# Residual update of two column blocks after cross-attention moved from VectorE to ScalarE and GpSimd, with its semaphores and step order

A Trainium2 kernel in raw Bass, reviewed for correctness before it was run.

## The reference

~~~python
import math
import jax
import jax.numpy as jnp
from jax import lax
import numpy as np
D_MODEL = 2048
BATCH = 1
SEQ = 256
DEPTH = 2
CHUNK = 64
Q_BLOCK = 128
N_MEM = 256
MAX_OFFSET = 4096
H_A = 4
DK_A = 64
DV_A = 2 * DK_A
H_B = 6
D_B = 128
FORGET_BIAS_CENTRE = 2.0
H_C = 6
Q_LORA = 512
KV_LORA = 256
D_NOPE = 64
D_ROPE = 32
DV_C = 128
ROPE_THETA = 10000.0
D_MIX = H_A * DV_A + H_B * D_B + H_C * DV_C
SPLIT_SIZES = (H_A * 2 * DK_A, H_A * 2 * DK_A, H_A * DV_A,
               H_B * D_B, H_B * D_B, H_B * D_B, H_B,
               Q_LORA, KV_LORA, D_ROPE)
D_IN = 2 * H_A * 2 * DK_A + H_A * DV_A + 3 * H_B * D_B + H_B + Q_LORA + KV_LORA + D_ROPE
N_BUCKETS = 32
MAX_DISTANCE = 512
H_X = 4
D_X = 128
D_FF = 4096
CONV_W = 3
EPS = 1e-6
NEG_INF = -1e30
kernel_name = "hymba_style_diff_fox_mla_streaming_trunk"
def _split_points():
    pts, acc = [], 0
    for s in SPLIT_SIZES[:-1]:
        acc += s
        pts.append(acc)
    return pts
def rms(x):
    xf = x.astype(jnp.float32)
    return (xf * lax.rsqrt(jnp.mean(xf * xf, axis=-1, keepdims=True) + EPS)).astype(x.dtype)
def rmsnorm(x, g):
    return rms(x) * g.astype(x.dtype)
def rope_angles(positions, dtype):
    inv = ROPE_THETA ** (-jnp.arange(0, D_ROPE, 2, dtype=jnp.float32) / D_ROPE)
    ang = positions.astype(jnp.float32)[..., None] * inv
    return jnp.cos(ang).astype(dtype), jnp.sin(ang).astype(dtype)
def apply_rope(t, cos, sin):
    t1, t2 = t[..., :D_ROPE // 2], t[..., D_ROPE // 2:]
    return jnp.concatenate([t1 * cos - t2 * sin, t2 * cos + t1 * sin], axis=-1)
def t5_bucket(rel):
    half = N_BUCKETS // 2
    max_exact = half // 2
    ret = jnp.where(rel > 0, half, 0)
    n = jnp.abs(rel)
    nf = jnp.maximum(n, 1).astype(jnp.float32)
    large = max_exact + (jnp.log(nf / max_exact) / math.log(MAX_DISTANCE / max_exact)
                         * (half - max_exact)).astype(jnp.int32)
    large = jnp.minimum(large, half - 1)
    return ret + jnp.where(n < max_exact, n, large)
def to_blocks(t):
    b, s = t.shape[0], t.shape[1]
    t = t.reshape((b, s // Q_BLOCK, Q_BLOCK) + t.shape[2:])
    return jnp.moveaxis(t, 1, 0)
def from_blocks(t):
    t = jnp.moveaxis(t, 0, 1)
    return t.reshape((t.shape[0], t.shape[1] * t.shape[2]) + t.shape[3:])
def hybrid_mixer(h, positions, rel_bias, w_in, b_forget, lam, lam_init,
                 q_norm, kv_norm, w_uq, w_ukv, head_norm, w_out):
    B, S, _ = h.shape
    f32 = jnp.float32
    qa, ka, va, qb, kb, vb, fb, cq, ckv, kr = jnp.split(h @ w_in, _split_points(), axis=-1)
    qa = qa.reshape(B, S, H_A, 2, DK_A)
    ka = ka.reshape(B, S, H_A, 2, DK_A)
    va = va.reshape(B, S, H_A, DV_A)
    lam = lam.astype(f32)
    lam_val = jnp.exp(jnp.sum(lam[0] * lam[1])) - jnp.exp(jnp.sum(lam[2] * lam[3])) + lam_init
    qb = qb.reshape(B, S, H_B, D_B)
    kb = kb.reshape(B, S, H_B, D_B)
    vb = vb.reshape(B, S, H_B, D_B)
    log_f = jax.nn.log_sigmoid(fb.astype(f32) + b_forget.astype(f32))
    cum_f = jnp.cumsum(log_f, axis=1)
    cum_f_k = jnp.transpose(cum_f, (0, 2, 1))
    cq = rmsnorm(cq, q_norm)
    ckv = rmsnorm(ckv, kv_norm)
    qc = (cq @ w_uq).reshape(B, S, H_C, D_NOPE + D_ROPE)
    kvc = (ckv @ w_ukv).reshape(B, S, H_C, D_NOPE + DV_C)
    qn, qr = qc[..., :D_NOPE], qc[..., D_NOPE:]
    kn, vc = kvc[..., :D_NOPE], kvc[..., D_NOPE:]
    cos, sin = rope_angles(positions, h.dtype)
    qr = apply_rope(qr, cos[:, :, None], sin[:, :, None])
    kr = apply_rope(kr, cos, sin)
    k_idx = jnp.arange(S)
    def attend_block(args):
        blk, qa_b, qb_b, fq_b, qn_b, qr_b, pq_b = args
        q_idx = blk * Q_BLOCK + jnp.arange(Q_BLOCK)
        chunk_ok = (k_idx[None, :] // CHUNK) <= (q_idx[:, None] // CHUNK)
        frame_ok = k_idx[None, :] <= q_idx[:, None]
        bucket = t5_bucket(positions[:, None, :] - pq_b[:, :, None])
        bias = jnp.moveaxis(rel_bias[bucket], -1, 1)[:, :, None].astype(f32)
        s_a = jnp.einsum('bqhmd,bkhmd->bhmqk', qa_b, ka).astype(f32) * DK_A ** -0.5 + bias
        p_a = jax.nn.softmax(jnp.where(chunk_ok, s_a, NEG_INF), axis=-1)
        p_a = p_a[:, :, 0] - lam_val * p_a[:, :, 1]
        o_a = jnp.einsum('bhqk,bkhd->bqhd', p_a.astype(va.dtype), va)
        s_b = (jnp.einsum('bqhd,bkhd->bhqk', qb_b, kb).astype(f32) * D_B ** -0.5
               + jnp.transpose(fq_b, (0, 2, 1))[..., None] - cum_f_k[:, :, None, :])
        p_b = jax.nn.softmax(jnp.where(frame_ok, s_b, NEG_INF), axis=-1)
        o_b = jnp.einsum('bhqk,bkhd->bqhd', p_b.astype(vb.dtype), vb)
        s_c = (jnp.einsum('bqhd,bkhd->bhqk', qn_b, kn)
               + jnp.einsum('bqhr,bkr->bhqk', qr_b, kr)).astype(f32) * (D_NOPE + D_ROPE) ** -0.5
        p_c = jax.nn.softmax(jnp.where(chunk_ok, s_c, NEG_INF), axis=-1)
        o_c = jnp.einsum('bhqk,bkhd->bqhd', p_c.astype(vc.dtype), vc)
        return o_a, o_b, o_c
    n_blk = S // Q_BLOCK
    o_a, o_b, o_c = lax.map(attend_block, (jnp.arange(n_blk), to_blocks(qa), to_blocks(qb),
                                           to_blocks(cum_f), to_blocks(qn), to_blocks(qr),
                                           to_blocks(positions)))
    o_a = rms(from_blocks(o_a)) * (1.0 - lam_init)
    o_b = rms(from_blocks(o_b))
    o_c = rms(from_blocks(o_c))
    o = jnp.concatenate([o_a.reshape(B, S, -1), o_b.reshape(B, S, -1), o_c.reshape(B, S, -1)],
                        axis=-1) * head_norm.astype(h.dtype)
    return o @ w_out
def memory_xattn(h, mem_n, wq, wkv, wo):
    B, S, _ = h.shape
    q = (h @ wq).reshape(B, S, H_X, D_X)
    k, v = jnp.split(mem_n @ wkv, 2, axis=-1)
    k = k.reshape(B, N_MEM, H_X, D_X)
    v = v.reshape(B, N_MEM, H_X, D_X)
    s = jnp.einsum('bqhd,bkhd->bhqk', q, k).astype(jnp.float32) * D_X ** -0.5
    p = jax.nn.softmax(s, axis=-1)
    o = jnp.einsum('bhqk,bkhd->bqhd', p.astype(v.dtype), v).reshape(B, S, H_X * D_X)
    return o @ wo
def conv_ffn(h, w_up, conv_w, conv_b, w_down):
    S = h.shape[1]
    u = h @ w_up
    up = jnp.pad(u, ((0, 0), (CONV_W - 1, 0), (0, 0)))
    c = conv_b.astype(h.dtype)
    for tap in range(CONV_W):
        c = c + up[:, tap:tap + S] * conv_w[tap]
    gate, val = jnp.split(c, 2, axis=-1)
    return (jax.nn.gelu(gate, approximate=True) * val) @ w_down
def setup_inputs(seed: int = 0) -> dict:
    key = jax.random.key(seed)
    ks = jax.random.split(key, 22)
    f32 = jnp.float32
    def nrm(k, shape, scale):
        return jax.random.normal(k, shape, f32) * scale
    def gain(k, shape):
        return 1.0 + 0.05 * jax.random.normal(k, shape, f32)
    x = nrm(ks[0], (BATCH, SEQ, D_MODEL), 1.0)
    mem = nrm(ks[1], (BATCH, N_MEM, D_MODEL), 1.0)
    offset = jax.random.randint(ks[2], (BATCH, 1), 0, MAX_OFFSET, dtype=jnp.int32)
    positions = offset + jnp.arange(SEQ, dtype=jnp.int32)[None, :]
    rel_bias = nrm(ks[3], (N_BUCKETS, H_A), 0.5)
    w_in = nrm(ks[4], (DEPTH, D_MODEL, D_IN), D_MODEL ** -0.5)
    b_forget = FORGET_BIAS_CENTRE + 0.5 * jax.random.normal(ks[5], (DEPTH, H_B), f32)
    lam = nrm(ks[6], (DEPTH, 4, DK_A), 0.1)
    q_norm = gain(ks[7], (DEPTH, Q_LORA))
    kv_norm = gain(ks[8], (DEPTH, KV_LORA))
    w_uq = nrm(ks[9], (DEPTH, Q_LORA, H_C * (D_NOPE + D_ROPE)), Q_LORA ** -0.5)
    w_ukv = nrm(ks[10], (DEPTH, KV_LORA, H_C * (D_NOPE + DV_C)), KV_LORA ** -0.5)
    head_norm = gain(ks[11], (DEPTH, D_MIX))
    w_out = nrm(ks[12], (DEPTH, D_MIX, D_MODEL), D_MIX ** -0.5)
    norm_gains = gain(ks[13], (DEPTH, 6, D_MODEL))
    mem_norm = gain(ks[14], (DEPTH, D_MODEL))
    wq_x = nrm(ks[15], (DEPTH, D_MODEL, H_X * D_X), D_MODEL ** -0.5)
    wkv_x = nrm(ks[16], (DEPTH, D_MODEL, 2 * H_X * D_X), D_MODEL ** -0.5)
    wo_x = nrm(ks[17], (DEPTH, H_X * D_X, D_MODEL), (H_X * D_X) ** -0.5)
    w_up = nrm(ks[18], (DEPTH, D_MODEL, 2 * D_FF), D_MODEL ** -0.5)
    conv_w = nrm(ks[19], (DEPTH, CONV_W, 2 * D_FF), CONV_W ** -0.5)
    conv_b = nrm(ks[20], (DEPTH, 2 * D_FF), 0.02)
    w_down = nrm(ks[21], (DEPTH, D_FF, D_MODEL), D_FF ** -0.5)
    return {"x": x, "mem": mem, "positions": positions, "rel_bias": rel_bias,
            "w_in": w_in, "b_forget": b_forget, "lam": lam, "q_norm": q_norm,
            "kv_norm": kv_norm, "w_uq": w_uq, "w_ukv": w_ukv, "head_norm": head_norm,
            "w_out": w_out, "norm_gains": norm_gains, "mem_norm": mem_norm,
            "wq_x": wq_x, "wkv_x": wkv_x, "wo_x": wo_x, "w_up": w_up,
            "conv_w": conv_w, "conv_b": conv_b, "w_down": w_down}
def reference(x, mem, positions, rel_bias, w_in, b_forget, lam, q_norm, kv_norm, w_uq, w_ukv,
              head_norm, w_out, norm_gains, mem_norm, wq_x, wkv_x, wo_x, w_up, conv_w, conv_b,
              w_down):
    for i in range(DEPTH):
        g = norm_gains[i]
        lam_init = 0.8 - 0.6 * math.exp(-0.3 * i)
        h = rmsnorm(x, g[0])
        y = hybrid_mixer(h, positions, rel_bias, w_in[i], b_forget[i], lam[i], lam_init,
                         q_norm[i], kv_norm[i], w_uq[i], w_ukv[i], head_norm[i], w_out[i])
        x = x + rmsnorm(y, g[1])
        mem_n = rmsnorm(mem, mem_norm[i])
        h = rmsnorm(x, g[2])
        x = x + rmsnorm(memory_xattn(h, mem_n, wq_x[i], wkv_x[i], wo_x[i]), g[3])
        h = rmsnorm(x, g[4])
        x = x + rmsnorm(conv_ffn(h, w_up[i], conv_w[i], conv_b[i], w_down[i]), g[5])
    return x
_drawn_inputs = setup_inputs
def setup_inputs(seed=0):
    import zlib
    import numpy as np
    out = dict(_drawn_inputs(seed))
    spreads = {}
    factors = {'conv_b': 2.82}
    for name, (base, spread) in spreads.items():
        noise = np.random.default_rng([zlib.crc32(name.encode()), seed]).standard_normal(out[name].shape)
        drawn = base * np.exp(spread * noise) if base else spread * noise
        out[name] = jnp.asarray(drawn.astype(out[name].dtype))
    for name, factor in factors.items():
        out[name] = (out[name] * factor).astype(out[name].dtype)
    return out
~~~

## The kernel before

This version passed the check below.

Parts that the change does not touch are left out, as marked.

~~~python
from contextlib import ExitStack
import numpy as np
import concourse.bass as bass
from concourse import mybir
F32 = mybir.dt.float32
F32R = mybir.dt.float32r
BF16 = mybir.dt.bfloat16
I32 = mybir.dt.int32
ALU = mybir.AluOpType
ACT = mybir.ActivationFunctionType
AX = mybir.AxisListType.X
P = 128
D, SEQ, DEPTH = 2048, 256, 2
TB = SEQ // P
KC = D // P
H_A, DK_A, H_B, D_B, H_C = 4, 64, 6, 128, 6
Q_LORA, KV_LORA, D_NOPE, D_ROPE = 512, 256, 64, 32
D_FF, H_X, D_X, CHUNK = 4096, 4, 128, 64
DQ_C = D_NOPE + D_ROPE
EPS, NEG = 1e-6, -1e30
HEADS = H_A + H_B + H_C
HR = D_ROPE // 2
C_QA, C_KA, C_VA, C_QB, C_KB, C_VB = 0, 512, 1024, 1536, 2304, 3072
C_F, C_CQ, C_CKV = 3840, 3846, 4358
PW = 1024
RAW = 8
SPL = 4
W_IN_GROUPS = [
# ... lines 29 to 37 left out
N_IN = sum(g[2] for g in W_IN_GROUPS)
P_OUT = N_IN
P_MEMK = P_OUT + 32
P_WQ = P_MEMK + 8
P_MEMV = P_WQ + 8
P_WO = P_MEMV + 8
P_UP = P_WO + 8
UPG = 16
P_DOWN = P_UP + 8 * UPG
NPIECES = P_DOWN + 64
assert NPIECES % RAW == 0 and all(p % RAW == 0 for p in (P_OUT, P_MEMK, P_WQ, P_MEMV, P_WO, P_UP, P_DOWN))
G_OUT = len(W_IN_GROUPS)
G_MEMK, G_WQ, G_MEMV, G_WO, G_DOWN, NGROUPS = G_OUT + 4, G_OUT + 6, G_OUT + 8, G_OUT + 9, G_OUT + 13, G_OUT + 17
HEAD_ORDER = [10, 11, 12, 13, 14, 15, 4, 5, 6, 7, 8, 9, 0, 1, 2, 3]
OUT_HEAD = 6
OUT_ORDER = ([(0, j) for j in range(OUT_HEAD)] + [(1, j) for j in range(OUT_HEAD)]
# ... lines 54 to 56 left out
NCOL = CCONV + 16 * UPG
RBF, RINIT = 0, H_B
NROW = RINIT + 2
NEAR = [1, 2, 3, 4, 5, 6, 7, 8, 14, 23, 39, 64, 108, 182, 305]
EDGES = [-t + 1 for t in NEAR] + NEAR
EDGE_ROWS = 32
NEVER = -3.0e38
C_INV, C_EDGE, C_PLUS, C_MINUS, C_SEL, C_H1 = 0, D_ROPE // 2, D_ROPE // 2 + 1, D_ROPE // 2 + 5, D_ROPE // 2 + 9, D_ROPE // 2 + 25
C_FSGN = C_H1 + DEPTH * KC
C_FSUB, C_FLO, C_FA, C_FONE, C_FNEG, C_FPOS = [C_FSGN + 1 + i for i in range(5)] + [C_FSGN + 6 + H_B]
NCONST = C_FPOS + H_B
BIAS_ROUNDS = [(0, i, 4, P) for i in range(2)] + [(1, i, 2, SEQ) for i in range(4)]
RSQRT_BITS = float(0x5f3759df)
SQ_DB = float(np.float32(np.sqrt(D_B)))
HEAD_SEQ = [("C", h) for h in range(H_C)] + [("B", h) for h in range(H_B)] + [("A", h) for h in range(H_A)]
def jobs_of(n):
    return [(n, m) for m in range(2 if HEAD_SEQ[n][0] == "A" else 1)]
JOB = {}
for _n in range(HEADS):
    for _j in jobs_of(_n):
        JOB[_j] = len(JOB)
BATCHES = {H_A + H_B: (HEADS, H_C - 1), H_A: (H_A + H_B, H_C + H_B - 1), 0: (H_A, HEADS - 1)}
BUSY_START, BUSY_WO, BUSY_LAYER = 11, 20, 13
OUT_BLOCKS = ((0, 3), (3, 5), (5, 7), (7, 8))
FFN_TURN = [
    ("wo", 0, 0), ("wo", 1, 0), ("y_part", 1), ("wo", 0, 1), ("y_square", 1, 0), ("y_root", 1, 0), ("wo", 1, 1),
    ("upd_tile", 1, 0, 0), ("y_square", 1, 1), ("upd_tile", 1, 0, 1), ("turn", ("h3_0", 0)), ("y_last", 1, 0),
    ("high", ("h3_0", 0)), ("y_root", 1, 1), ("upd_tile", 1, 1, 0), ("low", ("h3_0", 0)), ("turn", ("h3_1", 0)),
    ("upd_tile", 1, 1, 1), ("high", ("h3_1", 0)), ("hi", P_UP + 2), ("turn", ("h3", 1)), ("low", ("h3_1", 0)),
    ("high", ("h3", 1)), ("hi", P_UP + 3), ("y_last", 1, 1), ("upd", 1, 2), ("mm", P_UP + 0), ("lo", P_UP + 1),
    ("turn", ("h3", 2)), ("high", ("h3", 2)), ("low", ("h3", 1)), ("upd", 1, 3), ("mm", P_UP + 1), ("turn", ("h3", 3)),
    ("high", ("h3", 3)), ("lo", P_UP + 2), ("hi", P_UP + 4), ("low", ("h3", 2)), ("lo", P_UP + 3),
    ("mm", P_UP + 2), ("hi", P_UP + 5), ("upd", 1, 4), ("turn", ("h3", 4)), ("x_stats", 2, 0), ("lo", P_UP + 4),
    ("upd", 1, 5), ("high", ("h3", 4)), ("low", ("h3", 3)), ("upd", 1, 6), ("hi", P_UP + 6), ("turn", ("h3", 5)),
    ("upd", 1, 7), ("low", ("h3", 4)), ("high", ("h3", 5)), ("mm", P_UP + 3), ("hi", P_UP + 7), ("x_part", 2),
    ("mm", P_UP + 4), ("lo", P_UP + 5), ("turn", ("h3", 6)), ("low", ("h3", 5)), ("x_stats", 2, 1),
    ("high", ("h3", 6)), ("turn", ("h3", 7)), ("hi", P_UP + 8), ("high", ("h3", 7)), ("mm", P_UP + 5),
    ("lo", P_UP + 6), ("x_rstd", 2), ("low", ("h3", 6)), ("low", ("h3", 7)), ("hi", P_UP + 9), ("lo", P_UP + 7),
    ("R", "h3"), ("mm", P_UP + 6), ("mm", P_UP + 7), ("hi", P_UP + 10), ("hi", P_UP + 11), ("lo", P_UP + 8),
    ("lo", P_UP + 9), ("lo", P_UP + 10), ("lo", P_UP + 11)]
LAYER_TURN = [
    ("down", -2, 0), ("down", -1, 0), ("down", -2, 1), ("y_part", 2), ("down", -1, 1), ("y_square", 2, 0),
    ("y_root", 2, 0), ("upd_tile", 2, 0, 0), ("hi", 2), ("turn", ("h1_0", 0)), ("high", ("h1_0", 0)),
    ("upd_tile", 2, 0, 1), ("lo", 2), ("y_square", 2, 1), ("low", ("h1_0", 0)), ("y_root", 2, 1),
    ("turn", ("h1_0", 1)), ("cq_tile", 0, 0), ("upd_tile", 2, 1, 0), ("upd_tile", 2, 1, 1), ("upd", 2, 2),
    ("turn", ("h1_1", 0)), ("high", ("h1_0", 1)), ("low", ("h1_0", 1)), ("upd", 2, 3), ("turn", ("h1_1", 1)),
    ("turn", ("h1", 2)), ("hi", 3), ("high", ("h1_1", 0)), ("cq_tile", 1, 0), ("high", ("h1_1", 1)),
    ("high", ("h1", 2)), ("turn", ("h1", 3)), ("low", ("h1_1", 0)), ("low", ("h1_1", 1)), ("high", ("h1", 3)),
    ("upd", 2, 4), ("cq_tile", 0, 1), ("upd", 2, 5), ("turn", ("h1", 4)), ("high", ("h1", 4)), ("turn", ("h1", 5)),
    ("low", ("h1", 2)), ("lo", 3), ("hi", 4), ("y_last", 2, 0), ("y_last", 2, 1), ("cq_tile", 1, 1), ("mm", 2),
    ("x_stats", 0, 0), ("upd", 2, 6), ("low", ("h1", 3)), ("upd", 2, 7), ("lo", 4), ("hi", 5), ("low", ("h1", 4)),
    ("turn", ("h1", 6)), ("x_part", 0), ("hi", 6), ("high", ("h1", 5)), ("low", ("h1", 5)), ("x_stats", 0, 1),
    ("mm", 3), ("turn", ("h1", 7)), ("lo", 5), ("mm", 4), ("lo", 6), ("hi", 7), ("high", ("h1", 6)),
    ("high", ("h1", 7)), ("low", ("h1", 6)), ("lo", 7), ("low", ("h1", 7)), ("hi", 8), ("mm", 5), ("mm", 6),
    ("params",), ("hi", 9), ("hi", 10), ("lo", 8), ("lo", 9), ("x_rstd", 0), ("mm", 7), ("lo", 10), ("hi", 11),
    ("lo", 11)]
def layer_steps(layer):
    after = {}
# ... lines 115 to 217 left out
LAST_BY_TILE = 16 - SPL
LAYER_STEPS = [layer_steps(layer) for layer in range(DEPTH)]
STEPS = LAYER_STEPS[-1]
# ... lines 221 to 231 left out
BANKED = ("latent_T", "latent_qk_T", "head_T", "O", "T", "forget_scan", "R", "h1", "h1_0", "h1_1", "h2", "h3", "h3_0", "h3_1",
# ... lines 233 to 244 left out
ITEM = {key: w for w, key in enumerate(bank_items())}
LAST_ITEMS = {(layer, b): max((w, key) for key, w in ITEM.items() if key[0] == layer and w % 4 == b)[1]
              for layer in range(DEPTH) for b in range(4)}
GROUP = {g[0]: i for i, g in enumerate(W_IN_GROUPS)}
GROUP_END = {}
# ... lines 250 to 261 left out
T_GROUPS = [i for i, g in enumerate(W_IN_GROUPS) if g[1] == "T"] + [G_MEMK, G_MEMK + 1, G_WQ, G_WQ + 1]
T_BEFORE = dict(zip(T_GROUPS, [None] + T_GROUPS))
LATENT_CHUNKS = [[0, 1], [2], [3], [4], [5]]
TSPLITTED = ("latent_T", "head_T", "h1", "h1_0", "h1_1", "h2", "h3", "h3_0", "h3_1", "XO")
TSPLIT = {key: n for n, key in enumerate(k for k in ITEM if k[1][0] in TSPLITTED)}
# ... lines 267 to 273 left out
def build(nc, stream, x_in, x_t_in, mem_in, mem_t_in, pos_in, consts_in, cols_in, rows_in, lam_in, gains_in, out):
    with ExitStack() as ctx:
        def sem(name):
            return ctx.enter_context(nc.semaphore(name))
        base = (nc.sbuf_base + 31) // 32 * 32
        K = 1024
# ... lines 280 to 290 left out
        BIG = 112 * K
# ... lines 292 to 337 left out
        SCR = 176 * K
# ... lines 339 to 397 left out
        ps = ctx.enter_context(nc.psum_tensor("ps", [P, 8, 512], F32))
# ... lines 399 to 408 left out
        tsplit_hi = sem("tsplit_hi")
        x_here = [sem(f"x_here{i}") for i in range(4)]
        x_ready = sem("x_ready")
        x_sq = sem("x_sq")
        mem_sq = sem("mem_sq")
        memv_first = sem("memv_first")
        vx_first = sem("vx_first")
        lat_sq = sem("lat_sq")
        rstx_ready = sem("rstx_ready")
        rstm_ready = sem("rstm_ready")
        y_sq = sem("y_sq")
        y_half = sem("y_half")
        down_first = sem("down_first")
        wo_first = sem("wo_first")
        x_tile0 = sem("x_tile0")
        out_ready = sem("out_ready")
        gain_here = sem("gain_here")
        par_here = sem("par_here")
        mem_here = sem("mem_here")
        mem_x_here = sem("mem_x_here")
        mem_hi = sem("mem_hi")
        mem_tile = sem("mem_tile")
        first_here = sem("first_here")
        ypart_ready = sem("ypart_ready")
        ydev_ready = sem("ydev_ready")
        xpart_ready = sem("xpart_ready")
        xdev_ready = sem("xdev_ready")
        pos_here = sem("pos_here")
        x_t_here = [sem(f"x_t_here{i}") for i in range(5)]
        x_t_hi = sem("x_t_hi")
        x_t_done = sem("x_t_done")
# ... lines 440 to 483 left out
        bias_put = sem("bias_put")
        bias_got = sem("bias_got")
        def acc_slot(l, g):
            return (l * NGROUPS + g) % 2
        def acc_read(l, g):
            return acc_free[acc_slot(l, g)], (l * NGROUPS + g) // 2 + 2
        def item_read(l, item):
            w = ITEM[(l, item)]
            return bank_free[w % 4], w // 4 + 2
        def item_done(l, item):
            return bank_done, ITEM[(l, item)] + 1
        def x_block(l, k, i):
            return x_ready, l * 24 + (8 + 8 * k + i + 1)
        def last_square(l, k, tb):
            return y_sq, l * 24 + (15 if k == 1 else 23) + tb
        def x_by_scalar(l, k):
            return 2 * l + k // 2 if k == 2 or (k == 0 and l > 0) else 0
        def last_group(k):
            return G_WO + 3 if k == 1 else G_DOWN + 3
        def pieces_used(l, p):
            return split_free, l * NPIECES + (SPL + p)
        def score_tile_slot(n):
            return JOB[(n, 0)] % 3
        def acc(l, g, b):
            return ps[:, 2 * acc_slot(l, g) + b, :]
        def bank(l, item):
            return ps[:, 4 + ITEM[(l, item)] % 4, :]
        def tsplit_job(item, layer):
            kind, i = item
            two = [2 * i, 2 * i + 1]
            if kind in ("h1", "h1_0", "h1_1"):
                at = C_H1 + layer * KC
                return h_t, two, [consts[:, at + c:at + c + 1] for c in two]
            if kind == "h2":
                return h2_t, two, [cols[:, CG2 + c:CG2 + c + 1] for c in two]
            if kind in ("h3", "h3_0", "h3_1"):
                return h_t, two, [cols[:, CG4 + c:CG4 + c + 1] for c in two]
            if kind == "mem_T":
# ... lines 522 to 528 left out
        bias_hbm0 = nc.dram_tensor("bias_hbm0", (4 * H_A, 4, 8 * P), F32, kind="Internal").ap()
        bias_hbm1 = nc.dram_tensor("bias_hbm1", (4 * H_A, 4, 8 * SEQ), F32, kind="Internal").ap()
# ... lines 531 to 571 left out
        def _(pe):
# ... lines 573 to 586 left out
            for l in range(DEPTH):
# ... lines 588 to 673 left out
                def up_piece(half, j, p, last_bank=None):
# ... lines 675 to 677 left out
                    for cc in range(2):
                        c = 2 * j + cc
                        for n0 in ((2, 0) if last_bank in (0, 1) else (0, 2)):
                            pair = (n0 + 1, n0) if last_bank == n0 else (n0, n0 + 1)
                            for nt in pair:
                                if nt == last_bank and cc == 0:
                                    pe.wait_ge(*item_read(l, ("R", "h3")))
                                pe.matmul(ps[:, 4 * half + nt, :], hi[:, cc, nt * P:(nt + 1) * P], h_t[:, c, :, :],
                                          start=(c == 0), stop=False, skip_group_check=True)
# ... lines 687 to 707 left out
                def piece(p):
# ... lines 709 to 748 left out
                    else:
                        j = p - P_UP
                        if j == 0:
                            pe.wait_ge(*acc_read(l, G_WO + 2))
                            pe.wait_ge(up_free[0], l * (UPG // 2) + 1)
                            tile_ready(("h3_0", 0))
                            tile_ready(("h3_1", 0))
                            up_first(p)
                        else:
                            tile_ready(("h3", j))
                            up_piece(0, j, p)
                def wo_tile(j, tb):
                    p = P_WO + 6 + j
                    if j == 0 and tb == 0:
                        take_acc(G_WO + 3)
                    take_piece(p)
                    tile_ready(("XO", 2 * j + 1))
                    mm = nat_mm(G_WO + 3, p % SPL, 0, xo_t, [2 * j, 2 * j + 1], 512, j == 0, j == 1, tbs=(tb,))
                    if tb == 1:
                        mm.then_inc(split_free, 1)
                    elif j == 1:
                        mm.then_inc(wo_first, 1)
                def down_tile(g, p, j, tb):
                    take_piece(p)
                    mm = nat_mm(g, p % SPL, 0, act_t, [2 * j, 2 * j + 1], 512, False, j == 15, tbs=(tb,))
                    if tb == 1:
                        mm.then_inc(split_free, 1)
                    elif j == 15:
                        mm.then_inc(down_first, 1)
                def x_tile(step):
                    kind, i = step
                    if kind == "h1":
                        pe.wait_ge(*x_block(l - 1, 2, i))
                    else:
                        pe.wait_ge(*x_block(l, {"h2": 0, "h3": 1}[kind], i))
                    x_transposes(take_bank(step), i)
                for step in LAYER_STEPS[l]:
                    kind = step[0]
                    if kind in ("high", "low"):
                        continue
                    if kind == "turn":
                        step = step[1]
                        kind = step[0]
                    if kind == "mm":
                        piece(step[1])
                    elif kind in ("h1", "h2", "h3"):
                        x_tile(step)
                    elif kind == "down":
                        down_tile(G_DOWN + 3 - NGROUPS, step[1], 16 + step[1], step[2])
                    elif kind == "wo":
                        wo_tile(*step[1:])
                    elif kind in ("h1_0", "h1_1", "h3_0", "h3_1"):
                        i, tb = step[1], int(kind[3])
                        b = take_bank(step)
                        if step == ("h3_1", 0):
                            keep_ident(b, BUSY_WO)
                        if tb == 0:
                            pe.wait_ge(x_tile0, l * 4 + i + (1 if kind == "h3_0" else -1))
                        elif kind == "h3_1":
                            pe.wait_ge(*x_block(l, 1, i))
                        else:
# ... lines 810 to 813 left out
                    elif kind == "cq_tile":
                        j, tb = step[1:]
                        if j == 0 and tb == 0:
                            take_acc(0)
                            keep_ident(acc(l, 0, 0), BUSY_LAYER)
# ... lines 819 to 987 left out
        def _(act):
            def split_hi(slot, rslot, landed_count, piece_count, width=PW):
                act.wait_ge(landed[rslot], landed_count)
                act.wait_ge(split_free, piece_count)
                act.activation(w_hi[:, slot, 0:width], raw[:, rslot, 0:width], ACT.Copy).then_inc(hi_ready, 1)
            act.dma_start(consts[:], consts_in).then_inc(first_here, 16)
            def hi_tile(dst, chunks, gains, b):
# ... lines 995 to 1005 left out
            def x_t_chunk(c):
                act.wait_ge(x_t_here[c // 2 if c < 4 else c // 4 + 1], 16)
                act.activation(h_t[:, c, 0, :], x_t[:, c, :], ACT.Copy, scale=tsplit_job(("h1", c // 2), 0)[2][c % 2]).then_inc(x_t_hi, 1)
            for p in range(SPL):
                if p > 1:
# ... lines 1011 to 1013 left out
                act.wait_ge(split_free, p + 1)
                act.activation(w_hi[:, p, 0:512], raw[:, p, 0:512], ACT.Copy).then_inc(half_hi, 1)
                if p < 2:
                    x_t_chunk(2 * p)
                act.activation(w_hi[:, p, 512:1024], raw[:, p, 512:1024], ACT.Copy).then_inc(hi_ready, 1)
                if p < 2:
                    x_t_chunk(2 * p + 1)
# ... lines 1021 to 1024 left out
            for l in range(DEPTH):
# ... lines 1026 to 1045 left out
                def x_stats(k, half):
                    if l == 0 and k == 0:
                        act.wait_ge(x_here[2 * half], 16)
                        act.wait_ge(x_here[2 * half + 1], 16)
                    act.wait_ge(x_ready, l * 24 + (4 + 4 * half + 8 * k))
                    if half == 1:
                        act.wait_ge(x_sq, l * 6 + (2 * k + 1))
# ... lines 1053 to 1062 left out
                def t_evac_lo(g):
                    group_done(g)
                    if T_BEFORE[g] is not None:
                        act.wait_ge(*acc_read(l, T_BEFORE[g]))
                    act.activation(t_lo[:], ps[:, 2 * acc_slot(l, g):2 * acc_slot(l, g) + 2, SEQ:2 * SEQ], ACT.Copy).then_inc(t_lo_ready, 1)
                def y_squares(g, yk):
                    group_done(g)
                    if yk > 0:
                        act.wait_ge(y_sq, l * 24 + 2 * yk)
                    for tb in range(TB):
                        if tb == 1:
                            act.wait_ge(y_half, l * 10 + yk + (1 if yk < 7 else 0))
                        act.activation(junk[:, 512 * tb:512 * tb + 512], acc(l, g, tb), ACT.Square,
                                       accum_out=ysq[:, tb, yk % 4:yk % 4 + 1]).then_inc(y_sq, 1)
                def y_square(layer, k, tb):
                    if tb == 1:
                        act.wait_ge(*pieces_used(layer, P_UP if k == 1 else NPIECES))
                    elif k == 1:
                        act.wait_ge(wo_first, layer + 1)
# ... lines 1082 to 1090 left out
                def load_params():
                    act.wait_ge(x_ready, l * 24 + 8)
                    act.dma_start(cols[:], cols_in[l]).then_inc(par_here, 16)
                    act.dma_start(rows[:], rows_in[l].partition_broadcast(P)).then_inc(par_here, 16)
                    act.dma_start(lam_row[:], lam_in[l].partition_broadcast(P)).then_inc(par_here, 16)
                for step in LAYER_STEPS[l]:
# ... lines 1097 to 1110 left out
                    elif kind == "evac":
# ... lines 1112 to 1118 left out
                        if gi == G_MEMV:
                            act.wait_ge(rstm_ready, 1)
                            act.wait_ge(memv_first, l + 1)
                            act.activation(vx[:, 0, :], acc(l, gi, 0), ACT.Copy, scale=rst_m[:, 0:1]).then_inc(vx_first, 1)
                            group_done(gi)
                            act.activation(vx[:, 1, :], acc(l, gi, 1), ACT.Copy, scale=rst_m[:, 1:2]).then_inc(acc_free[acc_slot(l, gi)], 1)
                            continue
                        if gi >= G_MEMK:
# ... lines 1127 to 1154 left out
                                moves.append((tb, vb[:, tb, 512:768], a[:, 0:256]))
                                moves.append((tb, z_f[:, tb, :], a[:, 256:256 + H_B]))
                            elif name == "vb":
                                moves.append((tb, vb[:, tb, 0:512], a[:, 0:512]))
                        for tb, dst, src in moves:
                            kw = {"scale": rst_x[:, tb:tb + 1]} if scaled else {}
                            ins = act.activation(dst, src, ACT.Copy, **kw)
                        ins.then_inc(acc_free[acc_slot(l, gi)], 1)
                    elif kind == "bias":
                        i = step[1]
                        b = read_bank(step)
                        dst = bias_raw0[:, i, :] if i < 2 else bias_raw1[:, i - 2, :]
                        act.activation(dst, b, ACT.Copy).then_inc(bias_out, 1)
                        act.wait_ge(bias_out, i + 1)
                        act.sem_inc(bank_free[ITEM[(l, step)] % 4], 1)
                    elif step == ("trig", 3):
                        act.wait_ge(setup_dve, 1)
                        act.activation(trig[:], trig[:], ACT.Sin).then_inc(setup_act, 1)
                    elif step == ("latent", "squares_q"):
                        act.wait_ge(*acc_read(l, GROUP["cq"]))
                        act.wait_ge(x_sq, l * 6 + 2)
                        act.wait_ge(par_here, l * 48 + 48)
                        for tb in range(TB):
                            act.activation(junk[:, tb * 512:tb * 512 + 512], cq[:, tb, :], ACT.Square, accum_out=ssq[:, tb:tb + 1])
                    elif step == ("latent", "squares"):
                        act.wait_ge(*acc_read(l, GROUP["ckv"]))
                        for tb in range(TB):
                            ins = act.activation(junk[:, 1024 + tb * 256:1280 + tb * 256], ckv[:, tb, 0:256], ACT.Square,
                                                 accum_out=ssq[:, 2 + tb:3 + tb])
                        ins.then_inc(lat_sq, 1)
                    elif step == ("latent", "scale"):
                        act.wait_ge(rst_ready, l + 1)
                        for tb in range(TB):
                            act.activation(cq[:, tb, :], cq[:, tb, :], ACT.Copy, scale=rst[:, tb:tb + 1])
                        for tb in range(TB):
                            ins = act.activation(ckv[:, tb, 0:256], ckv[:, tb, 0:256], ACT.Copy, scale=rst[:, 2 + tb:3 + tb])
                        ins.then_inc(c_scaled, 1)
                    elif kind in TSPLITTED:
# ... lines 1193 to 1198 left out
                    elif kind == "R":
                        b = read_bank(step)
                        free_bank(act.activation((rm_t if step[1] == "mem" else r_t)[:], b[:, 0:SEQ], ACT.Copy), step)
                    elif kind == "osq":
                        n = step[1]
# ... lines 1204 to 1261 left out
                    elif step == ("forget", "exp"):
                        act.wait_ge(f_abs, l + 1)
                        act.activation(e_f[:], e_f[:], ACT.Exp, scale=-1.0).then_inc(f_exp, 1)
                    elif step == ("forget", "ln"):
                        act.wait_ge(f_one, l + 1)
# ... lines 1267 to 1283 left out
                def up_tail(i, half, j):
                    g = i * 2 + half
                    if j == 0:
                        act.wait_ge(*pieces_used(l, i * 16 + (P_UP + 8 * half + 8)))
                        act.wait_ge(up_free[1 - half], l * (UPG // 2) + i + (1 + half))
                        act.activation(up_lo[:], ps[:, 4 * half:4 * half + 4, SEQ:2 * SEQ], ACT.Copy).then_inc(up_lo_ready, 1)
                    if j == 3:
                        act.wait_ge(up_conv_ready, l * UPG + g + 1)
                        act.activation(up_g[:], up_c[:, 0:2, :], ACT.Gelu_apprx_tanh).then_inc(up_gelu_ready, 1)
                    if j == 5:
                        act.wait_ge(up_mul_ready, l * UPG + g + 2)
                        act.activation(act_t[:, bass.ds(2 * g, 2), 0, :], up_a[:], ACT.Copy).then_inc(up_hi_ready, 1)
                with act.Fori(0, UPG // 2 - 1) as i:
                    for j in range(8):
# ... lines 1298 to 1322 left out
        def _(dve):
# ... lines 1324 to 1427 left out
            for l in range(DEPTH):
# ... lines 1429 to 1467 left out
                def y_part(layer, k):
# ... lines 1469 to 1472 left out
                    dve.sem_inc(ypart_ready, 1)
                def y_root(layer, k, tb):
                    c = slice(tb, tb + 1)
                    dve.wait_ge(*last_square(layer, k, tb))
                    dve.tensor_scalar(nvar[:, c], ysq[:, tb, 3:4], -0.5 / D, ypart[:, tb, 2:3], ALU.mult, ALU.add)
                    dve.wait_ge(ydev_ready, layer * 4 + (2 * k + tb - 1))
                    st.done(dve.reciprocal(rst[:, c], ydev[:, c]))
                    st.done(dve.tensor_scalar(rtmp[:, c], rst[:, c], rst[:, c], nvar[:, c], ALU.mult, ALU.mult))
                    st.done(dve.scalar_tensor_tensor(rst[:, c], rtmp[:, c], 1.5, rst[:, c], ALU.add, ALU.mult))
                def x_part(k):
                    dve.wait_ge(x_sq, l * 6 + (2 * k + 1))
                    dve.tensor_scalar(xpart[:, :, 1:2], xsq[:, :, 0:1], -0.5 / D, -0.5 * EPS, ALU.mult, ALU.add)
                    st.done(dve.tensor_scalar(xpart[:, :, 0:1], xsq[:, :, 0:1], 1.0 / D, EPS, ALU.mult, ALU.add))
                    dve.sem_inc(xpart_ready, 1)
                def x_root(k):
                    dve.wait_ge(x_sq, l * 6 + (2 * k + 2))
# ... lines 1489 to 1493 left out
                        y = rst_x[:, tb:tb + 1]
                        ins = dve.tensor_scalar(rtmp[:, 8 + tb:9 + tb], y, y, nvar[:, 8 + tb:9 + tb], ALU.mult, ALU.mult)
                    st.done(ins)
                    st.done(dve.scalar_tensor_tensor(rst_x[:], rtmp[:, 8:8 + TB], 1.5, rst_x[:], ALU.add, ALU.mult))
                    dve.sem_inc(rstx_ready, 1)
                def y_last(layer, k, tb):
                    yt, gt = (y_a, gain_a) if k == 1 else (y_f, gain_f)
                    dve.wait_ge(*last_square(layer, k, tb))
                    st.done(dve.tensor_tensor(yt[:, 6:8, tb, :], acc(layer, last_group(k), tb).rearrange("p (b n) -> p b n", n=256),
                                              gt[:, 1536:2048].rearrange("p (b n) -> p b n", n=256), ALU.mult))
                def upd_tile(k, tb, i):
                    yt = y_a if k == 1 else y_f
                    c = slice(256 * i, 256 * i + 256)
                    dve.scalar_tensor_tensor(x[:, tb, c], yt[:, i, tb, :], rst[:, tb:tb + 1], x[:, tb, c],
                                             ALU.mult, ALU.add).then_inc(x_tile0 if tb == 0 else x_ready, 1)
                def x_update(yt, i):
                    for tb in range(TB):
                        c = slice(256 * i, 256 * i + 256)
                        ins = dve.scalar_tensor_tensor(x[:, tb, c], yt[:, i, tb, :], rst[:, tb:tb + 1], x[:, tb, c],
                                                       ALU.mult, ALU.add)
                    ins.then_inc(x_ready, 1)
                for step in LAYER_STEPS[l]:
                    kind = step[0]
                    if kind in ("turn", "high"):
                        continue
                    if kind == "low":
                        step = step[1]
                        kind = step[0]
                    if kind == "split" and l == 0 and step[1] < 2 * SPL:
                        continue
                    if kind in ("split", "lo"):
                        split(step[1])
                    elif kind == "tables":
                        edge_tables()
                    elif kind == "y_part":
                        y_part(l if step[1] == 1 else l - 1, step[1])
                    elif kind == "y_root":
                        y_root(l if step[1] == 1 else l - 1, *step[1:])
                    elif kind == "y_last":
                        k, tb = step[1:]
                        y_last(l if k == 1 else l - 1, k, tb)
                        if tb == 1:
                            dve.sem_inc(acc_free[acc_slot(l if k == 1 else l - 1, last_group(k))], 1)
                    elif kind == "upd_tile":
                        upd_tile(*step[1:])
                    elif kind == "evac":
                        gi = step[1]
# ... lines 1541 to 1583 left out
                    elif step == ("latent", "rstd"):
                        dve.wait_ge(lat_sq, l + 1)
                        rsqrt(rst[:, 0:4], 0, 4, [(ssq[:, 0:2], Q_LORA, 2), (ssq[:, 2:4], KV_LORA, 2)])
                        dve.sem_inc(rst_ready, 1)
                    elif step == ("latent", "rope_k"):
                        dve.wait_ge(*acc_read(l, GROUP["ckv"]))
# ... lines 1590 to 1600 left out
                    elif kind == "x_part":
                        x_part(step[1])
                    elif kind == "x_rstd" and x_by_scalar(l, step[1]):
                        x_root(step[1])
                    elif kind == "x_rstd":
                        dve.wait_ge(x_sq, l * 6 + 2 * step[1] + 2)
                        st.done(dve.tensor_reduce(xsum[:], xsq[:], AX, ALU.add))
                        rsqrt(rst_x[:], 8, 8 + TB, [(xsum[:], D, TB)])
                        dve.sem_inc(rstx_ready, 1)
                    elif kind == "mem_T":
                        dve.wait_ge(mem_hi, l * 8 + step[1] + 1)
                        c = 2 * step[1]
                        lo_tile(*tsplit_job(step, l), m_x[:, c:c + 2, :].rearrange("p c s -> p (c s)")).then_inc(mem_tile, 1)
                    elif kind == "mem_rstd":
                        dve.wait_ge(mem_sq, 2)
                        rsqrt(rst_m[:], 8, 8 + TB, [(ssq[:, 0:TB], D, TB)])
                        dve.sem_inc(rstm_ready, 1)
                    elif kind == "y_rstd":
                        y_rstd()
                    elif kind == "upd":
                        x_update(y_f if step[1] == 2 else y_a, step[2])
                    elif kind == "lam":
                        if l > 0:
                            dve.wait_ge(*item_read(l, ("h1", 7)))
                        dve.wait_ge(par_here, l * 48 + 48)
                        lp = lam_prod.rearrange("p a h d -> p (a h d)")[:, 0:128].rearrange("p (m d) -> p m d", m=2)
                        lrow = lam_row[:].rearrange("p (m a d) -> p m a d", m=2, a=2)
                        st.done(dve.tensor_tensor(lp, lrow[:, :, 0, :], lrow[:, :, 1, :], ALU.mult))
                        dve.tensor_reduce(lamv[:, 0:2], lp, AX, ALU.add).then_inc(lam_prod_ready, 1)
                        dve.wait_ge(lam_exp_ready, l + 1)
                        st.done(dve.tensor_tensor(lamv[:, 4:5], lamv[:, 3:4], lamv[:, 2:3], ALU.subtract))
                        st.done(dve.tensor_tensor(lamv[:, 4:5], lamv[:, 4:5], rows[:, RINIT:RINIT + 1], ALU.subtract))
                    elif kind == "XS":
                        h = step[1]
                        b = read_bank(step)
# ... lines 1636 to 1742 left out
                    elif kind == "onorm":
# ... lines 1744 to 1758 left out
                        ins.then_inc(on_ready, 1)
                dve.wait_ge(*item_read(l, ("R", "h3")))
                dve.sem_inc(gate, 1)
                def up_split(i, half, j):
# ... lines 1763 to 1819 left out
        def _(pool):
# ... lines 1821 to 1833 left out
            pool.wait_ge(pool_step, 5)
            pool.sem_inc(setup_pool, 1)
            pool.wait_ge(bias_out, 2)
            for s in range(4):
                pool.dma_start(bias_hbm0[:, s, :], bias_raw0[32 * s:32 * s + 4 * H_A].rearrange("p i n -> p (i n)")).then_inc(bias_put, 16)
            pool.wait_ge(bias_out, 6)
            for s in range(4):
                pool.dma_start(bias_hbm1[:, s, :], bias_raw1[32 * s:32 * s + 4 * H_A].rearrange("p i n -> p (i n)")).then_inc(bias_put, 16)
            pool.wait_ge(bias_put, 128)
            for g in range(4):
                q = slice(32 * g, 32 * g + 32)
                pool.dma_start(bias[q, :, 0:P], bias_hbm0[4 * g:4 * g + 4].rearrange("h s (x k) -> (s x) h k", k=P)).then_inc(bias_got, 16)
                pool.dma_start(bias[q, :, P:384], bias_hbm1[4 * g:4 * g + 4].rearrange("h s (x k) -> (s x) h k", k=SEQ)).then_inc(bias_got, 16)
            pool.wait_ge(bias_got, 128)
            pool.memset(bias[0:CHUNK, :, CHUNK:P], NEG).then_inc(pool_step, 1)
            pool.memset(bias[0:CHUNK, :, 384 - CHUNK:384], NEG).then_inc(pool_step, 1)
            pool.wait_ge(pool_step, 7)
            pool.sem_inc(bias_done, 1)
            for l in range(DEPTH):
                pool.wait_ge(par_here, l * 48 + 48)
                pool.sem_inc(gate, 1)
                with pool.Fori(0, UPG // 2) as i:
                    for half in range(2):
                        g = i * 2 + half
                        pool.wait_ge(up_mul_ready, l * UPG + g + 1)
                        pool.tensor_copy(cw[:], cols[:, bass.ds(g * 16 + CCONV, 16)]).then_inc(cw_ready, 1)
                        pool.wait_ge(cw_ready, l * UPG + g + 1)
                        pool.wait_ge(up_free[half], l * (UPG // 2) + i + 2)
                        pool.sem_inc(gate, 1)
                        for nt in range(4):
                            ins = pool.tensor_scalar(up_c[:, nt, :], up_u[:, nt, :], cw[:, 4 * nt + 2:4 * nt + 3],
                                                     cw[:, 4 * nt + 3:4 * nt + 4], ALU.mult, ALU.add)
                        ins.then_inc(up_aff_ready, 1)
def _stream(w):
    def piece(rows_cols, chunks):
        n = rows_cols.shape[1]
        a = rows_cols.reshape(chunks, P, n).transpose(1, 0, 2).reshape(P, chunks * n)
# ... lines 1871 to 1914 left out
def kernel(**inputs):
# ... lines 1916 to 1975 left out
    args = [nc.dram_tensor(n, a.shape, mybir.dt.from_np(a.dtype), kind="ExternalInput").ap() for n, a in arrays.items()]
    out = nc.dram_tensor("out", (SEQ, D), F32, kind="ExternalOutput").ap()
# ... lines 1978 to 1981 left out
~~~

## The change

The change relieves VectorE in the stretch between cross-attention and the feed-forward part. For column blocks 3 and 4, ScalarE multiplies the stored `y_a` by the row scale `rst` in place, and GpSimd adds the product to `x`. TensorE waits on the GpSimd result directly before it transposes those blocks. VectorE only passes the completion on to `x_ready`, so that every other count stays as it was. One up-projection matmul also moves behind the transpose of block 3.

~~~diff
--- before.py
+++ after.py
@@ -77,16 +77,17 @@
         JOB[_j] = len(JOB)
 BATCHES = {H_A + H_B: (HEADS, H_C - 1), H_A: (H_A + H_B, H_C + H_B - 1), 0: (H_A, HEADS - 1)}
 BUSY_START, BUSY_WO, BUSY_LAYER = 11, 20, 13
 OUT_BLOCKS = ((0, 3), (3, 5), (5, 7), (7, 8))
+POOLED = (3, 4)
 FFN_TURN = [
     ("wo", 0, 0), ("wo", 1, 0), ("y_part", 1), ("wo", 0, 1), ("y_square", 1, 0), ("y_root", 1, 0), ("wo", 1, 1),
-    ("upd_tile", 1, 0, 0), ("y_square", 1, 1), ("upd_tile", 1, 0, 1), ("turn", ("h3_0", 0)), ("y_last", 1, 0),
-    ("high", ("h3_0", 0)), ("y_root", 1, 1), ("upd_tile", 1, 1, 0), ("low", ("h3_0", 0)), ("turn", ("h3_1", 0)),
+    ("upd_tile", 1, 0, 0), ("y_scale", 0), ("y_square", 1, 1), ("upd_tile", 1, 0, 1), ("turn", ("h3_0", 0)), ("y_last", 1, 0),
+    ("high", ("h3_0", 0)), ("y_root", 1, 1), ("upd_tile", 1, 1, 0), ("low", ("h3_0", 0)), ("y_scale", 1), ("turn", ("h3_1", 0)),
     ("upd_tile", 1, 1, 1), ("high", ("h3_1", 0)), ("hi", P_UP + 2), ("turn", ("h3", 1)), ("low", ("h3_1", 0)),
     ("high", ("h3", 1)), ("hi", P_UP + 3), ("y_last", 1, 1), ("upd", 1, 2), ("mm", P_UP + 0), ("lo", P_UP + 1),
-    ("turn", ("h3", 2)), ("high", ("h3", 2)), ("low", ("h3", 1)), ("upd", 1, 3), ("mm", P_UP + 1), ("turn", ("h3", 3)),
-    ("high", ("h3", 3)), ("lo", P_UP + 2), ("hi", P_UP + 4), ("low", ("h3", 2)), ("lo", P_UP + 3),
+    ("turn", ("h3", 2)), ("high", ("h3", 2)), ("low", ("h3", 1)), ("upd", 1, 3), ("turn", ("h3", 3)),
+    ("high", ("h3", 3)), ("mm", P_UP + 1), ("lo", P_UP + 2), ("hi", P_UP + 4), ("low", ("h3", 2)), ("lo", P_UP + 3),
     ("mm", P_UP + 2), ("hi", P_UP + 5), ("upd", 1, 4), ("turn", ("h3", 4)), ("x_stats", 2, 0), ("lo", P_UP + 4),
     ("upd", 1, 5), ("high", ("h3", 4)), ("low", ("h3", 3)), ("upd", 1, 6), ("hi", P_UP + 6), ("turn", ("h3", 5)),
     ("upd", 1, 7), ("low", ("h3", 4)), ("high", ("h3", 5)), ("mm", P_UP + 3), ("hi", P_UP + 7), ("x_part", 2),
     ("mm", P_UP + 4), ("lo", P_UP + 5), ("turn", ("h3", 6)), ("low", ("h3", 5)), ("x_stats", 2, 1),
@@ -420,8 +421,11 @@
         y_half = sem("y_half")
         down_first = sem("down_first")
         wo_first = sem("wo_first")
         x_tile0 = sem("x_tile0")
+        root_ready = sem("root_ready")
+        x_pool = sem("x_pool")
+        y_scaled = sem("y_scaled")
         out_ready = sem("out_ready")
         gain_here = sem("gain_here")
         par_here = sem("par_here")
         mem_here = sem("mem_here")
@@ -495,8 +499,10 @@
         def x_block(l, k, i):
             return x_ready, l * 24 + (8 + 8 * k + i + 1)
         def last_square(l, k, tb):
             return y_sq, l * 24 + (15 if k == 1 else 23) + tb
+        def x_pooled(l, i):
+            return x_pool, l * 2 + i - 2
         def x_by_scalar(l, k):
             return 2 * l + k // 2 if k == 2 or (k == 0 and l > 0) else 0
         def last_group(k):
             return G_WO + 3 if k == 1 else G_DOWN + 3
@@ -778,8 +784,10 @@
                 def x_tile(step):
                     kind, i = step
                     if kind == "h1":
                         pe.wait_ge(*x_block(l - 1, 2, i))
+                    elif kind == "h3" and i in POOLED:
+                        pe.wait_ge(*x_pooled(l, i))
                     else:
                         pe.wait_ge(*x_block(l, {"h2": 0, "h3": 1}[kind], i))
                     x_transposes(take_bank(step), i)
                 for step in LAYER_STEPS[l]:
@@ -1166,8 +1174,13 @@
                         dst = bias_raw0[:, i, :] if i < 2 else bias_raw1[:, i - 2, :]
                         act.activation(dst, b, ACT.Copy).then_inc(bias_out, 1)
                         act.wait_ge(bias_out, i + 1)
                         act.sem_inc(bank_free[ITEM[(l, step)] % 4], 1)
+                    elif kind == "y_scale":
+                        tb = step[1]
+                        act.wait_ge(root_ready, 2 * l + tb + 1)
+                        for i in POOLED:
+                            act.activation(y_a[:, i, tb, :], y_a[:, i, tb, :], ACT.Copy, scale=rst[:, tb:tb + 1]).then_inc(y_scaled, 1)
                     elif step == ("trig", 3):
                         act.wait_ge(setup_dve, 1)
                         act.activation(trig[:], trig[:], ACT.Sin).then_inc(setup_act, 1)
                     elif step == ("latent", "squares_q"):
@@ -1505,8 +1518,10 @@
                     yt = y_a if k == 1 else y_f
                     c = slice(256 * i, 256 * i + 256)
                     dve.scalar_tensor_tensor(x[:, tb, c], yt[:, i, tb, :], rst[:, tb:tb + 1], x[:, tb, c],
                                              ALU.mult, ALU.add).then_inc(x_tile0 if tb == 0 else x_ready, 1)
+                    if k == 1 and i == 0:
+                        dve.sem_inc(root_ready, 1)
                 def x_update(yt, i):
                     for tb in range(TB):
                         c = slice(256 * i, 256 * i + 256)
                         ins = dve.scalar_tensor_tensor(x[:, tb, c], yt[:, i, tb, :], rst[:, tb:tb + 1], x[:, tb, c],
@@ -1616,8 +1631,11 @@
                         rsqrt(rst_m[:], 8, 8 + TB, [(ssq[:, 0:TB], D, TB)])
                         dve.sem_inc(rstm_ready, 1)
                     elif kind == "y_rstd":
                         y_rstd()
+                    elif kind == "upd" and step[1] == 1 and step[2] in POOLED:
+                        dve.wait_ge(*x_pooled(l, step[2]))
+                        dve.sem_inc(x_ready, 1)
                     elif kind == "upd":
                         x_update(y_f if step[1] == 2 else y_a, step[2])
                     elif kind == "lam":
                         if l > 0:
@@ -1851,8 +1869,15 @@
             pool.sem_inc(bias_done, 1)
             for l in range(DEPTH):
                 pool.wait_ge(par_here, l * 48 + 48)
                 pool.sem_inc(gate, 1)
+                for tb in range(TB):
+                    for i in POOLED:
+                        pool.wait_ge(y_scaled, 4 * l + 2 * tb + i - 2)
+                        c = slice(256 * i, 256 * i + 256)
+                        ins = pool.tensor_tensor(x[:, tb, c], y_a[:, i, tb, :], x[:, tb, c], ALU.add)
+                        if tb == 1:
+                            ins.then_inc(x_pool, 1)
                 with pool.Fori(0, UPG // 2) as i:
                     for half in range(2):
                         g = i * 2 + half
                         pool.wait_ge(up_mul_ready, l * UPG + g + 1)
~~~

## The check

The check is the build for the chip, then a run in the instruction-level simulator with its race detector on. The run must end, and the outputs must be finite and agree with the reference within bounds. The ways it can end:

A. it passes
B. a data race: two accesses to the same memory (SBUF, PSUM or DRAM) that nothing orders, a PSUM bank conflict among them
C. a semaphore race: a wait that different increments can meet, or an increment or clear that is not ordered with a wait and can change what the wait sees
D. deadlock or hang: instructions wait on each other for ever, whether the build finds the cycle, the simulator stops, or the run times out
E. NaN or inf turns up in an output or on the way
F. wrong values: finite, but they differ from the reference by more than the check allows
G. a read of memory that was never written or still holds another tile's data, or an access out of bounds
H. the build refuses the kernel: no space, an operand or instruction that the hardware rules do not allow, or a check of the builder such as low-precision accumulation
I. the chip stops the program with an error

## The review, before the run

**New counts, both layers.** `root_ready` rises once per `upd_tile(1, tb, 0)`, so twice a layer, and ScalarE waits for `2 * l + tb + 1`. `y_scaled` rises four times a layer in the order (tb0,3), (tb0,4), (tb1,3), (tb1,4). GpSimd waits for `4 * l + 2 * tb + i - 2`, which gives 1, 2, 3, 4 in the same order. `x_pool` rises twice a layer and is awaited at `2l+1` and `2l+2`. Each of the three has one producing engine, and all counts agree.

**`rst` and `y_a` into ScalarE.** `y_root` ends in `st.done(...)` before `upd_tile` and `dve.sem_inc(root_ready, 1)`, so `rst[:, tb]` has landed. The `y_a` blocks 3 and 4 come from earlier VectorE evacuations, and `y_last` writes only blocks 6:8. No one else reads the blocks scaled in place. VectorE waits for `x_pooled(l, 4)` before it can reuse `y_a` or `rst`. Safe.

**`x` into GpSimd.** The previous write (k=0), the h2 transposes and the ScalarE statistics all precede the `root_ready`/`y_scaled` chain. Only the tb=1 adds signal, but the passing code already relies on in-order GpSimd completion with four `up_c` operations and one increment. Later `x` updates follow VectorE's `x_pool` wait. Safe.

**Deadlock.** `y_scale 0` follows `y_square 1 0` on ScalarE and, through `root_ready`, `y_root 1 0` on VectorE. `y_scale 1` follows `high h3_0` and `y_square 1 1`; the latter VectorE needs before it can raise `root_ready` a second time. GpSimd reaches its adds before its `Fori`. On TensorE, `turn h3 3` needs only `x_pool` and the bank last used by `h3_0`. `mm P_UP+1` moving later delays only `hi P_UP+5`, which still comes after it in the list. No cycle.

**Numerics.** The multiply is rounded before the add, which is negligible. Shapes are [128, 256] on both sides, and no PSUM operand reaches GpSimd.

**`x_ready`: least trust.** All k=1 increments used to be completions of VectorE instructions, which finish in order. Blocks 3 and 4 now use:

`dve.wait_ge(*x_pooled(l, step[2]))`
`dve.sem_inc(x_ready, 1)`

A standalone increment is sequencer work. The Trainium skill's page "PSUM — Partial Sum Buffer" says such an increment waits only for earlier instructions to be dispatched, not completed. The code elsewhere respects this: `act.wait_ge(bias_out, i + 1)` precedes `act.sem_inc(bank_free...)`, and `st.done` precedes most VectorE increments.

With l = 0, block 1 leaves `x_ready` at 18. `upd 1 2` raises it to 19 when its second `scalar_tensor_tensor` completes. `upd 1 3` raises it to 20 from the sequencer. TensorE's `turn h3 2` waits for `x_block(0, 1, 2)`, which is 19.

What orders completion of block 2 before the forwarded increment? Between them VectorE runs only `lo P_UP+1` and `low h3 1`. Their inputs are an earlier weight piece and the transpose of block 1. The `x_pool` wait leads back through `y_scaled` to `root_ready`, which was raised at `upd_tile 1 1 0`, before block 2 was issued. No visible `st.done` falls after `upd 1 2`.

So 19 can be reached either by block 2 completing or by the forwarded increment for block 3. In the second case TensorE would transpose a block 2 still being written. Real timing makes that unlikely, since two other VectorE operations intervene, so values would probably be right. A detector that judges by ordering should object.

The increments for blocks 4 and 5 look safe. Block 4's forward follows block 3's on the same sequencer, and `low h3 2` depends on the transpose of block 2. Block 5's completion comes later still.

The remaining doubt is whether the detector treats a standalone increment as ordered behind earlier completions on its own engine. A completion wait hidden inside `split` or `lo_tile` would also close the gap.

A 0.39, B 0.08, C 0.43, D 0.04, E 0.01, F 0.02, G 0.01, H 0.01, I 0.01

Forecast: C

## The result

The version failed with a semaphore race.

~~~text
SemaphoreRace: PE (I-3527) waits for semaphore $124 x_ready >= 19, which can be met by DVE (I-13694) (incremented it to 19) and also by DVE (I-13701) (incremented it to 20): on hardware the wait may pass after either.
~~~

## The repair

A later version passed the same check. Against the failing version:

~~~diff
--- before.py
+++ after.py
@@ -1627,18 +1627,19 @@
                         c = 2 * step[1]
                         lo_tile(*tsplit_job(step, l), m_x[:, c:c + 2, :].rearrange("p c s -> p (c s)")).then_inc(mem_tile, 1)
                     elif kind == "mem_rstd":
                         dve.wait_ge(mem_sq, 2)
                         rsqrt(rst_m[:], 8, 8 + TB, [(ssq[:, 0:TB], D, TB)])
                         dve.sem_inc(rstm_ready, 1)
                     elif kind == "y_rstd":
                         y_rstd()
                     elif kind == "upd" and step[1] == 1 and step[2] in POOLED:
+                        dve.wait_ge(*x_block(l, 1, step[2] - 1))
                         dve.wait_ge(*x_pooled(l, step[2]))
                         dve.sem_inc(x_ready, 1)
                     elif kind == "upd":
                         x_update(y_f if step[1] == 2 else y_a, step[2])
                     elif kind == "lam":
                         if l > 0:
                             dve.wait_ge(*item_read(l, ("h1", 7)))
                         dve.wait_ge(par_here, l * 48 + 48)
                         lp = lam_prod.rearrange("p a h d -> p (a h d)")[:, 0:128].rearrange("p (m d) -> p m d", m=2)
~~~

## Why

**The count.** `x_block(l, k, i)` is `x_ready` at `l * 24 + (8 + 8 * k + i + 1)`. For l = 0, k = 1 the blocks 0, 1, 2, 3, 4 stand at 17, 18, 19, 20, 21. The two tb = 1 `upd_tile` steps bring `x_ready` to 18. `("upd", 1, 2)` brings it to 19 through `ins.then_inc(x_ready, 1)` in `x_update`, so that increment fires when the last VectorE instruction of block 2 completes.

**The fault.** Block 3 is now pooled, and its increment to 20 comes from these lines:

`dve.wait_ge(*x_pooled(l, step[2]))`
`dve.sem_inc(x_ready, 1)`

The increment hangs on no VectorE instruction. It needs only the GpSimd count and its turn in the VectorE stream. That turn does not require block 2 to be complete.

The GpSimd count does not require it either. The chain runs back from `x_pool` through `y_scaled` to `root_ready`. The second `root_ready` increment of the layer follows `upd_tile(1, 1, 0)`, which stands before `("upd", 1, 2)` in `FFN_TURN`. Between `("upd", 1, 2)` and `("upd", 1, 3)` VectorE has only `("lo", P_UP + 1)` and `("low", ("h3", 1))`.

So two increments of `x_ready`, one on completion and one standing alone, have no order between them. TensorE's `("turn", ("h3", 2))` waits for `x_block(0, 1, 2)`, which is 19. The count moves from 18 to 19 by whichever increment lands first.

**The message.** The tool says that a TensorE wait for `x_ready >= 19` can be met by the VectorE instruction that made it 19 and also by the one that made it 20. By value, the wait is that of `h3` block 2, I-13694 is the completion of block 2, and I-13701 is the forwarded increment for block 3. This match of numbers to lines rests on the arithmetic. The message names no source line.

**The repair.** It adds one line, `dve.wait_ge(*x_block(l, 1, step[2] - 1))`, before the `x_pool` wait.

For block 3 of layer 0 it holds VectorE until `x_ready` is 19. The increment to 20 stands behind this wait in the same stream, so only the completion of block 2 can make it 19. The forwarded increment then follows that completion, and the wait at 19 has one possible source. In layer 1 every number is 24 higher and the argument is the same.

This is a cure and not a silencing, because the order is enforced in the program itself. The cost is that VectorE waits for its own earlier instruction to finish.

For block 4 the line waits for 20, which the standalone increment for block 3 supplies. Whether that trip needs the wait is not settled, since the repair was run only with the wait in both trips.

**What has no part in it.** `y_scale` on ScalarE, the GpSimd adds, the counts of `root_ready`, `y_scaled` and `x_pool`, the direct TensorE wait on `x_pooled`, and the moved `("mm", P_UP + 1)` are all unchanged in the version that passed.

**Not settled.** The bodies of `split` and `lo_tile` are left out above. The result shows that nothing in them orders the two increments for the detector. By the message, I-13694 made the count 19 and I-13701 made it 20, so in the simulated run the completion of block 2 came first. No run shows the other order.

## On a chip

It could do harm on a chip: the Trainium skill's page "PSUM — Partial Sum Buffer" says that a sequencer-only instruction waits for earlier ones to be dispatched, not completed, so the forwarded increment may fire early and TensorE may transpose a block of `x` that is still being written. The window looks narrow, since other VectorE work stands between the two increments. No run on hardware is shown.

## The review in hindsight

The forecast was right, and the review gave the wait, the value 19 and both increments that the tool later named. Three steps decided it. The review treated `dve.sem_inc(x_ready, 1)` as sequencer work, where the old increment was a completion. It counted 18, 19, 20 in layer 0. It followed `x_pool` back to `root_ready` and found it raised before block 2 was issued.

There is a real flaw. The review called the increment for block 4 safe partly because "`low h3 2` depends on the transpose of block 2". That transpose passes on the very wait at 19 that is in doubt, so it proves nothing about the completion of block 2. If block 2 were late enough, the forwards for blocks 3 and 4 could together bring `x_ready` from 18 to 20. No run shows this case, and the repair's wait at block 3 closes it as well.

## What to carry to other kernels

When work moves to another engine and its old engine only forwards the count, check what kind of increment replaces the old one. A standalone `sem_inc` is not by itself ordered behind the completion of earlier instructions on its own engine, so a semaphore that mixes the two kinds can reach a value by the wrong increment. For each forwarded increment that follows a completion increment of the same semaphore, find the wait (or, for a completion on its own engine, the wait or explicit drain) that proves the completion increment has landed, and if there is none, add one before it; if it is a wait for that value, check that no other increment can meet that wait in its place. Do not accept as proof of order an instruction that was itself released by the wait in question.
